# A change to a kernel

A Trainium2 kernel in Tile. Each change is traced through the code before it is run; then its result is given, and at the end why.

## The inputs

From the reference program:

~~~python
D_MODEL = 1024
BATCH = 1
SEQ = 512
DEPTH = 2
DEC_BATCH = 8
DEC_SEQ = 8
PAST_LEN = 2048
PAGE_SIZE = 128
N_A_LAYERS = DEPTH // 2
N_B_LAYERS = DEPTH - N_A_LAYERS
EXPAND = 2
D_INNER = EXPAND * D_MODEL
A_HEAD_K = 128
A_HEADS = D_INNER // A_HEAD_K
A_HEAD_V = D_INNER // A_HEADS
A_CHUNK = 32
B_HEAD_DIM = 64
B_HEADS = D_INNER // B_HEAD_DIM
B_KV_HEADS = B_HEADS // 8
B_GROUP = B_HEADS // B_KV_HEADS
WINDOW = 128
KV_WIDTH = 2 * B_KV_HEADS * B_HEAD_DIM
EPS = 1e-6
F32 = jnp.float32
kernel_name = 'yoco_hgrn2_swa_sink_step'
_drawn_inputs = setup_inputs
def setup_inputs(seed: int = 0) -> dict:
    key = jax.random.key(seed)
    ks = jax.random.split(key, 17)
    nrm = lambda k, shape, s=1.0: s * jax.random.normal(k, shape, F32)
    wb = min(WINDOW, PAST_LEN)
    return {
        'x_prompt': nrm(ks[0], (BATCH, SEQ, D_MODEL)),
        'x_sample': nrm(ks[1], (DEC_BATCH, DEC_SEQ, D_MODEL)),
        'state_hgrn': nrm(ks[2], (N_A_LAYERS, DEC_BATCH, A_HEADS, A_HEAD_K, A_HEAD_V), 0.3),
        'cache_kv_window': nrm(ks[3], (DEC_BATCH, wb, 2, B_KV_HEADS, B_HEAD_DIM)),
        'w_in_a': nrm(ks[4], (N_A_LAYERS, D_MODEL, 4 * D_INNER), D_MODEL ** -0.5),
        'w_out_a': nrm(ks[5], (N_A_LAYERS, D_INNER, D_MODEL), D_INNER ** -0.5),
        'norm_a': 1.0 + nrm(ks[6], (N_A_LAYERS, D_MODEL), 0.02),
        'onorm_a': 1.0 + nrm(ks[7], (N_A_LAYERS, A_HEAD_V), 0.02),
        'lower_bounds_a': 1.0 + nrm(ks[8], (N_A_LAYERS, D_INNER), 0.5),
        'norm_kv': 1.0 + nrm(ks[9], (D_MODEL,), 0.02),
        'w_kv': nrm(ks[10], (D_MODEL, KV_WIDTH), D_MODEL ** -0.5),
        'w_in_b': nrm(ks[11], (N_B_LAYERS, D_MODEL, 2 * D_INNER), D_MODEL ** -0.5),
        'w_out_b': nrm(ks[12], (N_B_LAYERS, D_INNER, D_MODEL), D_INNER ** -0.5),
        'norm_b': 1.0 + nrm(ks[13], (N_B_LAYERS, D_MODEL), 0.02),
        'sinks_b': nrm(ks[14], (N_B_LAYERS, B_HEADS)),
        'norm_f': 1.0 + nrm(ks[15], (D_MODEL,), 0.02),
    }
def setup_inputs(seed=0):
    import zlib
    import numpy as np
    out = dict(_drawn_inputs(seed))
    spreads = {}
    factors = {'state_hgrn': 2.936,
     'onorm_a': 5.14,
     'norm_kv': 2.845,
     'norm_b': 8.0,
     'sinks_b': 7.788,
     'norm_f': 2.846}
    for name, (base, spread) in spreads.items():
        noise = np.random.default_rng([zlib.crc32(name.encode()), seed]).standard_normal(out[name].shape)
        drawn = base * np.exp(spread * noise) if base else spread * noise
        out[name] = jnp.asarray(drawn.astype(out[name].dtype))
    for name, factor in factors.items():
        out[name] = (out[name] * factor).astype(out[name].dtype)
    return out
~~~

## The kernel

This version passes the check below. Parts that the changes do not touch are left out, as marked.

~~~python
import itertools
import math
from contextlib import ExitStack
import concourse.bass as bass
import concourse.tile as tile
from concourse import mybir
from concourse._compat import with_exitstack
from concourse.masks import make_identity
F32 = mybir.dt.float32
F32R = mybir.dt.float32r
I32 = mybir.dt.int32
U8 = mybir.dt.uint8
# ... lines 13 to 15 left out
P = 128
D = 1024
KT = D // P
LP = 512
DB = 8
DL = 8
LS = DB * DL
T = LP + LS
HN = T // 2
DI = 2048
NH = 16
NC = LP // P
NHB = 32
HD = 64
NG = 4
EPS = 1e-6
NEG = -1e30
CLAMP = 20.0
# ... lines 34 to 41 stand in the diff
SUM_POOL = (1, 2, 3, 4, 5)
FILL = 2
# ... lines 44 to 51 stand in the diff
    a = t if isinstance(t, bass.AP) else t[:, :]
    pd = a.ap[0]
    return bass.AP(
        tensor=a.tensor,
        offset=a.offset + p0 * pd[0] + off,
        ap=[[pd[0], pd[1] if np_ is None else np_]] + [list(d) for d in dims],
    )
@with_exitstack
# ... lines 60 to 84 left out
):
    nc = tc.nc
    act, dve, pool, pe, sp = nc.scalar, nc.vector, nc.gpsimd, nc.tensor, nc.sync
    act.preload_act_table_set("natural_log_exp_and_others")
    cst = ctx.enter_context(tc.tile_pool(name="cst", bufs=1))
    wts = ctx.enter_context(tc.tile_pool(name="wts", bufs=2))
    res = ctx.enter_context(tc.tile_pool(name="res", bufs=1))
    pactx = ctx.enter_context(ExitStack())
    ps = {
        "m": pactx.enter_context(tc.tile_pool(name="psm", bufs=2, space=PSUM)),
        "x": pactx.enter_context(tc.tile_pool(name="psx", bufs=4, space=PSUM)),
    }
    def misc(name):
        return ps["x"].tile([P, 512], F32, tag="x", name=name)
    def main(name):
        return ps["m"].tile([P, 2, 512], F32, tag="m", name=name)
    def half(name):
        return ps["m"].tile([P, 512], F32, tag="m", name=name)
    def early(by=EARLY):
        return tc.high_priority(offset=by)
    ident = cst.tile([P, P], F32, name="ident")
# ... lines 106 to 142 left out
    pv = misc("pv")
    pe.transpose(pv[:, :64], vecs, ident[:64, :64])
# ... lines 145 to 147 left out
        r, _ = vcol[name]
        return vT[:, r + i : r + i + 1]
    hT = res.tile([P, KT, T], F32, name="hT")
    xhi = res.tile([P, KT, T], F32R, name="xhi")
    xlo = res.tile([P, KT, T], F32R, name="xlo")
    def split_weights(src, name, parts=None):
        n = src.shape[1] * src.shape[2]
        raw = wts.tile([P, 1024], F32, tag="raw", name=f"raw_{name}", bufs=3)
# ... lines 156 to 176 stand in the diff
            for k in kts:
                for j in js:
                    pe.matmul(
                        pm[:, j, :HN],
                        w[:, k * width + c0 : k * width + c0 + P],
                        x(k, j),
                        start=n == 0 and k == kts[0],
                        stop=n == 2 and k == kts[-1],
                    )
            if n < 2:
                yield
    def merged(steps, chunks, ns, nc_):
        done = k = 0
        for ask in steps:
            k += ask is None
            while done * ns < k * nc_ or done < (ask or 0):
                next(chunks, None)
                done += 1
        for _ in chunks:
            pass
    def xview(t):
        return lambda k, j: t[:, k, j * HN : (j + 1) * HN]
    def ps2(pm):
        return pm[:, :, :HN]
    def s2(t):
        return t.rearrange("p (j n) -> p j n", j=2)
    ssq = cst.tile([P, 5], F32, name="ssq")
    for i in range(5):
        n = P if i < 4 else LS
# ... lines 206 to 208 left out
        if i in SQ_DVE:
            dve.tensor_tensor_reduce(junk[:n], xts[i][:n], xts[i][:n], 1.0, 0.0, ALU.mult, ALU.add, accum_out=q)
        else:
            act.activation(junk[:n], xts[i][:n], AF.Square, accum_out=q)
        act.activation(q, q, AF.Ln, bias=eps_c[:n], scale=1.0 / D)
        act.activation(q, q, AF.Exp, scale=-0.5)
# ... lines 215 to 226 left out
    def residual(i):
# ... lines 228 to 230 left out
        for c in range(2):
            pt = misc(f"pr{i}_{c}").rearrange("p (k t) -> p k t", k=4)[:, :, :n]
# ... lines 233 to 256 left out
    si = cst.tile([P, P], I32, name="si")
    ti = cst.tile([P, P], I32, name="ti")
    pool.iota(si, [[0, P]], base=0, channel_multiplier=1)
    pool.iota(ti, [[1, P]], base=0, channel_multiplier=0)
    m_hi = cst.tile([P, P], F32, name="m_hi")
    levels = {hh: cst.tile([P, P], U8, name=f"m{hh}u") for hh in (8, 0)}
    with tc.tile_pool(name="mtp", bufs=1) as mtp:
# ... lines 264 to 279 left out
    pool.iota(bi, [[0, 4]], base=0, channel_multiplier=1)
# ... lines 281 to 284 left out
    def out_product(w_out, k0, ogs):
        nk = len(ogs)
        wd = 256 if nk > 2 else 512
        for mc in range(D // wd):
            src = w_out[0, k0 * P : (k0 + nk) * P, mc * wd : (mc + 1) * wd].rearrange("(k p) c -> p k c", p=P)
            whi, wlo = split_weights(src, f"o{k0}_{mc}")
            for c in range(wd // P):
                m = mc * (wd // P) + c
                pm = main(f"po{k0}_{m}")
                for _ in product(
# ... lines 295 to 299 left out
                    width=wd,
                    c0=c * P,
# ... lines 302 to 308 left out
    def out_scaled(w_out, k0, ogs, gname, one):
        nk = len(ogs)
        wd = 256 if nk > 2 else 512
        for mc in range(D // wd):
            src = w_out[0, k0 * P : (k0 + nk) * P, mc * wd : (mc + 1) * wd].rearrange("(k p) c -> p k c", p=P)
# ... lines 314 to 341 left out
    def out_last(w_out, k0, ogs, each, between):
        nk = len(ogs)
        wd = 1024 // nk
        ws = []
        for mc in range(nk):
            src = w_out[0, k0 * P : (k0 + nk) * P, mc * wd : (mc + 1) * wd].rearrange("(k p) c -> p k c", p=P)
            parts = [view(x, [[1, 1024]], off=1024 * mc) for x in (xhi[:, 0, :], xlo[:, 0, :])]
            ws.append(split_weights(src, f"o{k0}_{mc}", parts))
        for j in range(2):
            for m in range(KT):
                pm = half(f"pz{k0}_{j}_{m}")
                product_half(pm, *ws[m * P // wd], lambda k: ogs[k], j, wd, m * P % wd, nk)
                h1 = hT[:, m, j * HN : (j + 1) * HN]
                with tc.high_priority(offset=BOOST):
                    dve.tensor_add(h1, h1, pm[:, :HN])
                    each(j, m)
                between(j, m)
# ... lines 359 to 371 left out
        act.activation(rt, rt, AF.Exp, scale=-0.5)
# ... lines 373 to 381 left out
    with ExitStack() as actx:
        wk = actx.enter_context(tc.tile_pool(name="wk", bufs=1))
        ogp = actx.enter_context(tc.tile_pool(name="ogp", bufs=5))
        per = actx.enter_context(tc.tile_pool(name="per", bufs=1))
# ... lines 386 to 388 left out
        dve.memset(view(rmask, [[8, 8], [1, 1]], off=LP), 0.0)
# ... lines 390 to 512 left out
        def head_rec(h, st, outs):
# ... lines 514 to 559 left out
            KL = wk.tile([P, 2, T], F32, tag="KL", name=f"KL{h}", bufs=1)
# ... lines 561 to 634 left out
            ks = wk.tile([P, 2 * P], F32R, tag="ks", name=f"ks{h}", bufs=1)
# ... lines 636 to 676 left out
            po = misc(f"poT{h}")
# ... lines 678 to 683 left out
            rs = wk.tile([P, 5], F32, tag="rs", name=f"rs{h}", bufs=2)
# ... lines 685 to 723 left out
            oh = ogp.tile([P, T], F32R, tag="oh", name=f"oh{h}")
            ol = ogp.tile([P, T], F32R, tag="ol", name=f"ol{h}")
# ... lines 726 to 728 left out
        def woven(steps, chunks, n):
            done = 0
# ... lines 731 to 737 left out
        st = {}
        for _ in head_main(0, st):
            pass
        for h in range(NH):
            nxt, chunks, n = {}, [], 0
# ... lines 743 to 746 left out
            if h + 1 < NH:
                chunks.append(head_main(h + 1, nxt))
                n += 12
            else:
                chunks.append(out_product(w_out_a, NH - 4, outs[:FILL]))
                n += 8
            woven(head_rec(h, st, outs), itertools.chain(*chunks), n)
            for i in ((0, 1), (2,), (3,), (4,))[h] if h < 4 else ():
                residual(i)
            st = nxt
        out_scaled(w_out_a, NH - 4 + FILL, outs[FILL:], "norm_kv", tt)
        pactx.close()
        ps["m"] = ctx.enter_context(tc.tile_pool(name="psmb", bufs=PSMB, space=PSUM))
# ... lines 760 to 772 stand in the diff
        for bp in range(1, 4):
            dve.tensor_copy(smask[:, bp, :P], smask[:, 0, :P])
        c7 = tb.tile([P, LS], I32, name="c7")
        cb = tb.tile([P, LS], I32, name="cb")
        pb6 = tb.tile([P, LS], I32, name="pb6")
        fut = tb.tile([P, LS], F32, name="fut")
        dve.tensor_scalar(c7, ti[:, :LS], 7, None, ALU.bitwise_and)
        dve.tensor_scalar(cb, ti[:, :LS], 3, None, ALU.logical_shift_right)
        dve.tensor_scalar(pb6, si[:, :LS], 6, None, ALU.logical_shift_right)
        dve.tensor_tensor(fut, c7, pi7[:, :LS], ALU.is_gt)
        for bp in range(4):
            o = smask[:, bp, P:]
            dve.tensor_tensor(o, cb, pb6, ALU.not_equal)
            dve.tensor_tensor(o, o, fut, ALU.max)
            if bp < 3:
                dve.tensor_scalar(pb6, pb6, 2, None, ALU.add)
        dve.tensor_scalar(smask, smask, NEG, None, ALU.mult)
# ... lines 790 to 797 stand in the diff
        ph8 = per.tile([P, 8], I32, name="ph8")
        dve.tensor_scalar(ph8, si[:, :8], 3, None, ALU.logical_shift_right)
        dve.tensor_scalar(ph8, ph8, 7, None, ALU.bitwise_and)
        dve.tensor_tensor(smk8, ph8, ti[:, :8], ALU.is_equal)
        s8 = per.tile([P, NG, 8], F32, name="s8")
        dve.tensor_tensor(s8, snk.rearrange("p (g h) -> p g h", h=8), view(smk8, [[0, NG], [1, 8]]), ALU.mult)
        dve.tensor_reduce(snr, s8, mybir.AxisListType.X, ALU.add)
        dve.tensor_scalar(nsnr, snr, -1.0, None, ALU.mult)
        ckv = cache_kv_window.rearrange("b s k g d -> s b k (g d)")
        def load_cache(c):
            ck = wts.tile([P, 1024], F32, tag="raw", name=f"ck{c}", bufs=3).rearrange("p (b n) -> p b n", b=DB)
            sp.dma_start(ck, ckv[:, :, 0, c * P : (c + 1) * P])
            cv = per.tile([P, DB, P], F32, tag="cv", name=f"cv{c}", bufs=1)
            sp.dma_start(cv, ckv[:, :, 1, c * P : (c + 1) * P])
            kcT = per.tile([P, DB, P], F32, tag="kcT", name=f"kcT{c}", bufs=1)
            for b2 in range(2):
                pt = misc(f"pkc{c}_{b2}")
                for q in range(4):
# ... lines 816 to 830 stand in the diff
            return xhi[:, k, :], xlo[:, k, :]
        ab = bctx.enter_context(tc.tile_pool(name="ab", bufs=1))
        with tc.tile_pool(name="kvx", bufs=1) as kvx:
            kvo = kvx.tile([P, 512], F32, name="kvo")
            kvs = kvx.tile([LS, 512], F32, name="kvs")
            kvw = [w_kv[:, c * P : (c + 1) * P].rearrange("(k p) c -> p k c", p=P) for c in range(4)]
            kfs = []
            for c0 in range(0, 4, 2):
                ws = [split_weights(kvw[c], f"kv{c}") for c in (c0, c0 + 1)]
                kf = [kvx.tile([P, T], F32, tag=f"kf{c % 2}", name=f"kf{c}", bufs=2) for c in (c0, c0 + 1)]
                for j in range(2):
                    for c in range(2):
                        pm = half(f"pkv{c0 + c}_{j}")
                        product_half(pm, *ws[c], bx, j)
                        if c0 == 0 and c == 0:
# ... lines 846 to 857 left out
            for c in range(4):
                kf = kfs[c]
                if c < 2:
                    for gi in range(2):
                        g = 2 * c + gi
                        r0 = slice(64 * gi, 64 * gi + 64)
                        for s in range(2):
                            o0 = slice(64 * s, 64 * s + 64)
                            act.copy(KDh[o0, g, :], kf[r0, :LP])
                        same, other = r0, slice(64 - 64 * gi, 128 - 64 * gi)
                        for o0 in (same, other):
                            dve.tensor_tensor(KDl[o0, g, :], kf[r0, :LP], KDh[r0, g, :].bitcast(F32), ALU.subtract)
                    act.copy(kS[:, c, :], kf[:, LP:])
                    pt = misc(f"pkw{c}")
                    pe.transpose(pt[:, :P], kf[:, LP - P : LP], ident)
                    pe.transpose(pt[:LS, P : 2 * P], kf[:, LP:], ident)
                    dve.tensor_copy(kvo[:, c * P : (c + 1) * P], pt[:, :P])
                    dve.tensor_copy(kvs[:, c * P : (c + 1) * P], pt[:LS, P : 2 * P])
                else:
                    g0 = 2 * (c - 2)
                    pt = misc(f"pvw{c}")
# ... lines 879 to 889 stand in the diff
                    dve.tensor_copy(kvs[:, c * P : (c + 1) * P], pt2[:LS, :P])
            dve.tensor_copy(vS, kvs[:, 256:])
            with tc.issue_after(kfi.ins):
                act.dma_start(co[:, : P - DL, :], ci[:, DL:, :])
            sp.dma_start(kvw_prompt[0].rearrange("s k g d -> s (k g d)"), kvo)
            for bb in range(DB):
                sp.dma_start(co[bb, P - DL :, :], kvs[bb * DL : (bb + 1) * DL, :])
# ... lines 897 to 981 stand in the diff
            def first(bp):
                nm = f"s{g}_{bp}"
                ps = misc(f"sc{nm}")
                for e in range(2):
                    bb = 2 * bp + e
                    rows = slice(64 * e, 64 * e + 64)
                    q = Qs[gr, bb, :, :].rearrange("p h i -> p (h i)")
                    pe.matmul(ps[rows, :P], q, kcT[gr, bb, :], start=True, stop=True)
                    pe.matmul(ps[rows, P:192], q, kS[gr, g // 2, :], start=True, stop=True)
                Pt = ab.tile([P, 192], F32, tag="Ps", name=f"P{nm}", bufs=2)
                st = ab.tile([P, 4], F32, tag="sts", name=f"st{nm}", bufs=2)
                dve.tensor_tensor_reduce(
                    Pt, ps[:, :192], smask[:, bp, :], 0.125, NEG, ALU.add, ALU.max, accum_out=st[:, 0:1]
                )
                dve.scalar_tensor_tensor(st[:, 0:1], st[:, 0:1], -1.0, nsnr[:, g : g + 1], ALU.mult, ALU.min)
                act.activation(st[:, 1:2], snr[:, g : g + 1], AF.Exp, bias=st[:, 0:1])
# ... lines 998 to 1002 left out
            def second(bp, Pt):
                nm = f"s{g}_{bp}"
                pt = misc(f"pt{nm}")
# ... lines 1006 to 1011 left out
            def third(bp, pT):
                cs = slice(64 * (g % 2), 64 * (g % 2) + 64)
                for e in range(2):
# ... lines 1015 to 1017 left out
                    pe.matmul(
                        o, vS[:, 64 * g : 64 * g + 64], pT[:LS, 1, 64 * e : 64 * e + 64], start=False, stop=True
                    )
            Pts, pTs = {}, {}
            for t in range(6):
                if t < 4:
                    Pts[t] = first(t)
                if 0 <= t - 1 < 4:
                    pTs[t - 1] = second(t - 1, Pts.pop(t - 1))
                yield
                if 0 <= t - 2:
                    third(t - 2, pTs.pop(t - 2))
            oS = ab.tile([P, 4, LS], F32, tag="oS", name=f"oS{g}", bufs=1)
            for par in range(2):
                act.copy(
                    oS[64 * par : 64 * par + 64, :, :].rearrange("p m (b i) -> p m b i", i=8),
                    view(po[:64, :], [[16, 4], [64, 8], [1, 8]], off=8 * par),
                )
            dve.tensor_mul(oS, oS, sgS)
            for q, (oh, ol) in enumerate(heads[4 * g : 4 * g + 4]):
                act.copy(oh[:, LP:], oS[:, q, :])
                dve.tensor_tensor(ol[:, LP:], oS[:, q, :], oh[:, LP:].bitcast(F32), ALU.subtract)
        def queries(i, Qs, QS):
            g, pp = i // 2, i % 2
            gr = slice(64 * (g % 2), 64 * (g % 2) + 64)
            hv = [slice(64 * par, 64 * par + 64) for par in range(2)]
            for pr in range(2):
                m = 2 * i + pr
# ... lines 1046 to 1066 stand in the diff
            g, pp = i // 2, i % 2
            for pr in range(2):
                m = 2 * i + pr
                c = DI + m * P
                w = split_weights(w_in_b[0, :, c : c + P].rearrange("(k p) c -> p k c", p=P), f"bg{m}")
                for j in range(2):
                    pm = half(f"pbg{m}_{j}")
                    product_half(pm, *w, bx, j)
                    n = min(HN, LP - j * HN)
                    with early(EARLYB):
                        act.copy(sgt[:, pr, j * HN : j * HN + n], pm[:, :n])
                        if j == 1:
                            dve.tensor_copy(sgS[:, 2 * pp + pr, :], pm[:, n:HN])
                    if j == 1:
                        silu(sgt[:, pr, :], ab.tile([P, LP], F32, tag="lb", name=f"lb{m}", bufs=1))
                        if pp == 1 and pr == 1:
                            silu(sgS, ab.tile([P, 4, LS], F32, tag="oS", name=f"lbs{g}", bufs=1))
                    yield
        def out_halves(w_out, k0, ogs):
            nk = len(ogs)
            for mc in range(2):
                src = w_out[0, k0 * P : (k0 + nk) * P, mc * 512 : (mc + 1) * 512].rearrange("(k p) c -> p k c", p=P)
                w = split_weights(src, f"o{k0}_{mc}")
                for c in range(4):
                    m = 4 * mc + c
                    for j in range(2):
                        pm = half(f"po{k0}_{m}_{j}")
                        product_half(pm, *w, lambda k: ogs[k], j, 512, c * P, nk)
                        h1 = hT[:, m, j * HN : (j + 1) * HN]
                        with early(EARLYB):
                            dve.tensor_add(h1, h1, pm[:, :HN])
                    if c % 2:
                        yield
        def silu(x, l):
            act.activation(l, x, AF.Abs)
            act.activation(l, l, AF.Exp, scale=-1.0)
            act.activation(l, l, AF.Ln, bias=1.0)
            dve.scalar_tensor_tensor(l, x, 0.0, l, ALU.min, ALU.subtract)
            act.activation(l, l, AF.Exp)
            dve.tensor_mul(x, x, l)
        def new_group(g):
# ... lines 1108 to 1172 stand in the diff
        sql, hgl = [
            per.tile([P, DB, P], F32, tag=t, name=n, bufs=1).rearrange("p a b -> p (a b)")[:, :T]
            for t, n in (("cv", "sql"), ("kcT", "hgl"))
        ]
        def rows(i):
            return slice(i * P, i * P + P) if i < 4 else slice(LP, T)
        def turn(i, k):
            if k % 4 == 0:
                pys[i, k // 4] = half(f"py{i}_{k}") if (i, k) == (4, 4) else misc(f"py{i}_{k}")
            n = P if i < 4 else LS
            src = hgl if k == KT - 1 else hT[:, k, :]
            pe.transpose(pys[i, k // 4][:n, k % 4 * P : (k % 4 + 1) * P], src[:, rows(i)], ident)
        def each(j, m):
            r = slice(j * HN, (j + 1) * HN)
            h1 = hT[:, m, r]
# ... lines 1188 to 1190 left out
            else:
                sq = (
                    ab.tile([P, LP], F32, tag="lb", name=f"fsq{j}_{m}", bufs=1)[:, :HN] if m < KT - 1 else sql[:, r]
# ... lines 1194 to 1201 left out
        def finish(j):
# ... lines 1203 to 1214 left out
            for i in tiles[j]:
                n = P if i < 4 else LS
                rc = rtok[:n, i : i + 1]
                yt = (
                    wts.tile([P, D], F32, tag="raw", name=f"yt{i}", bufs=3)
                    if j
                    else ab.tile([P, D], F32, tag="P", name=f"yt{i}", bufs=2)
                )
                act.activation(yt[:n, :512], pys[i, 0][:n, :], AF.Copy, scale=rc)
                dve.tensor_scalar(yt[:n, 512:], pys[i, 1][:n, :], rc, None, ALU.mult)
                sp.dma_start(tokens(i, (y_prompt, y_sample)), yt[:n, :])
        def between(j, m):
            if j and m == LAG0:
                finish(0)
            if j:
                for k in range(m - LAG, (m if m == KT - 1 else m - LAG) + 1):
                    if k >= 0:
                        for i in tiles[1]:
# ... lines 1233 to 1239 stand in the diff
    "state_hgrn",
    "cache_kv_window",
    "w_in_a",
    "w_out_a",
    "norm_a",
    "onorm_a",
    "lower_bounds_a",
    "norm_kv",
    "w_kv",
    "w_in_b",
    "w_out_b",
    "norm_b",
    "sinks_b",
# ... lines 1253 to 1262 left out
def kernel(**inputs):
# ... lines 1264 to 1270 left out
    for name in _INS:
        a = _np.ascontiguousarray(inputs[name])
        arrays[f"in_{name}_dram"] = a
        args.append(nc.dram_tensor(f"in_{name}_dram", a.shape, _mybir.dt.from_np(a.dtype), kind="ExternalInput").ap())
    for i, (shape, dtype) in enumerate(_OUTS):
        dt = _mybir.dt.from_np(_np.dtype(dtype))
        args.append(nc.dram_tensor(f"out_{i}_dram", shape, dt, kind="ExternalOutput").ap())
# ... lines 1278 to 1281 left out
~~~

## The check

Each version is built for the chip and then run in the instruction-level simulator with its race detector on. The run must end, and the outputs must be finite and agree with the reference within bounds. A version can fail by a data race, a semaphore race, a deadlock, NaN or inf, wrong values, a read of memory that it has not written, or a refusal by the build. The simulator fills memory that was never written with NaN and refuses most reads of bytes that still belong to an earlier tile. Tile gives a tile its slot at its first write; tiles of one tag take their slots in the order in which the code first writes them, while other ready work may be reordered; a deadlock over slots is found when the kernel is built.

## Change 1, to the kernel above

~~~diff
--- before.py
+++ after.py
@@ -34,8 +34,11 @@
 SHIFT = 2.0 ** 14
 TINY = 2.0 ** -62
 LO_DVE = 3
+LO_B = 0
+LOB = 'b'
+OL_POOL = False
 EARLY = 100
-EARLYB = 100
+EARLYB = 0
 EARLYI = 400
 BOOST = 800
 SQ_DVE = ()
@@ -44,8 +47,14 @@
 PSMB = 4
 ASK = (3, 4, 5, 6, 7, 8, 10)
 VB = 1
-EXTRA = 3
+EXTRA = 4
 LAG = 2
+W = 192
+STEPS = 150
+SAMPLE = (3, 6, 9, 11, 13, 15)
+VD = 1
+LOWB = 1
+GATE_POOL = False
 LAG0 = 1
 NORM_POOL = (3,)
 def view(t, dims, off=0, p0=0, np_=None):
@@ -156,21 +165,23 @@
         sp.dma_start(raw[:, :n].rearrange("p (a c) -> p a c", a=src.shape[1]), src)
         hi, lo = parts or [wts.tile([P, 1024], F32R, tag=t, name=f"{t}_{name}") for t in ("whi", "wlo")]
         act.copy(hi[:, :n], raw[:, :n])
-        c = n * LO_DVE // 8
+        c = n * (LO_B if name[0] in LOB else LO_DVE) // 8
         for eng, r in ((dve, slice(0, c)), (pool, slice(c, n))):
             if r.start < r.stop:
                 eng.tensor_tensor(lo[:, r], raw[:, r], hi[:, r].bitcast(F32), ALU.subtract)
         return hi, lo
-    def product_half(pm, whi, wlo, x, j, width=P, c0=0, nk=KT):
+    def product_cols(pm, whi, wlo, x, c0, c1, width=P, w0=0, nk=KT):
         terms = [(k, w, i) for w, i in ((whi, 0), (whi, 1), (wlo, 0)) for k in range(nk)]
         for n, (k, w, i) in enumerate(terms):
             pe.matmul(
-                pm[:, :HN],
-                w[:, k * width + c0 : k * width + c0 + P],
-                x(k)[i][:, j * HN : (j + 1) * HN],
+                pm[:, : c1 - c0],
+                w[:, k * width + w0 : k * width + w0 + P],
+                x(k)[i][:, c0:c1],
                 start=n == 0,
                 stop=n == len(terms) - 1,
             )
+    def product_half(pm, whi, wlo, x, j, width=P, w0=0, nk=KT):
+        product_cols(pm, whi, wlo, x, j * HN, (j + 1) * HN, width, w0, nk)
     def product(pm, whi, wlo, xh, xl, width=P, c0=0, js=(0, 1), kts=range(KT)):
         kts = list(kts)
         for n, (w, x) in enumerate(((whi, xh), (whi, xl), (wlo, xh))):
@@ -760,13 +771,21 @@
         ps["x"] = ctx.enter_context(tc.tile_pool(name="psxb", bufs=8 - PSMB, space=PSUM))
     with ExitStack() as bctx:
         per = bctx.enter_context(tc.tile_pool(name="perb", bufs=1))
-        amask = per.tile([P, 2, P], F32, name="amask")
-        dve.tensor_tensor(amask[:, 0, :], ti, si, ALU.is_lt)
-        dve.tensor_tensor(amask[:, 1, :], ti, si, ALU.is_gt)
-        dve.tensor_scalar(amask, amask, NEG, None, ALU.mult)
+        amask = per.tile([P, W], F32, name="amask")
         smask = per.tile([P, 4, 192], F32, name="smask")
         tmpb = tc.tile_pool(name="tmpb", bufs=1)
         tb = tmpb.__enter__()
+        jx = tb.tile([P, W], I32, name="jx")
+        ix = tb.tile([P, W], I32, name="ix")
+        far = tb.tile([P, W], F32, name="far")
+        pool.iota(jx, [[1, W]], base=0, channel_multiplier=0)
+        pool.iota(ix, [[0, W]], base=0, channel_multiplier=1)
+        dve.tensor_scalar(ix, ix, 63, None, ALU.bitwise_and)
+        dve.tensor_tensor(amask, jx, ix, ALU.is_lt)
+        dve.tensor_scalar(ix, ix, P, None, ALU.add)
+        dve.tensor_tensor(far, jx, ix, ALU.is_gt)
+        dve.tensor_tensor(amask, amask, far, ALU.max)
+        dve.tensor_scalar(amask, amask, NEG, None, ALU.mult)
         pi7 = tb.tile([P, P], I32, name="pi7")
         dve.tensor_scalar(pi7, si, 7, None, ALU.bitwise_and)
         dve.tensor_tensor(smask[:, 0, :P], ti, pi7, ALU.is_lt)
@@ -790,8 +809,12 @@
         tmpb.__exit__(None, None, None)
         snk = per.tile([P, NHB], F32, name="snk")
         sp.dma_start(snk, bass.AP(tensor=sinks_b.tensor, offset=sinks_b.offset, ap=[[0, P], [1, NHB]]))
-        nsnk = per.tile([P, NHB], F32, name="nsnk")
-        dve.tensor_scalar(nsnk, snk, -1.0, None, ALU.mult)
+        snk2 = per.tile([P, NH], F32, name="snk2")
+        for par in range(2):
+            src = bass.AP(tensor=sinks_b.tensor, offset=sinks_b.offset + par, ap=[[0, 64], [2, NH]])
+            sp.dma_start(snk2[64 * par : 64 * par + 64, :], src)
+        nsnk2 = per.tile([P, NH], F32, name="nsnk2")
+        dve.tensor_scalar(nsnk2, snk2, -1.0, None, ALU.mult)
         snr = per.tile([P, NG], F32, name="snr")
         nsnr = per.tile([P, NG], F32, name="nsnr")
         smk8 = per.tile([P, 8], F32, name="smk8")
@@ -816,15 +839,12 @@
                     pe.transpose(pt[:, q * P : (q + 1) * P], ck[:, b2 * 4 + q, :], ident)
                 act.copy(kcT[:, 4 * b2 : 4 * b2 + 4, :], pt.rearrange("p (b s) -> p b s", b=4))
             return kcT, cv
-        cache = load_cache(0)
+        caches = [load_cache(0)]
         ci = cache_kv_window.rearrange("b s k g d -> b s (k g d)")
         co = kvw_sample.rearrange("b s k g d -> b s (k g d)")
         KDh = per.tile([P, NG, LP], F32R, name="KDh")
         KDl = per.tile([P, NG, LP], F32R, name="KDl")
-        Vh = per.tile([P, NC, 576], F32R, name="Vh")
-        Vl = per.tile([P, NC, 576], F32R, name="Vl")
-        for t in (Vh, Vl):
-            pool.memset(t.bitcast(F32), 0.0)
+        Vc = per.tile([P, NC, NG, P], F32R, name="Vc")
         kS = per.tile([P, 2, LS], F32, name="kS")
         vS = per.tile([LS, 256], F32, name="vS")
         def bx(k):
@@ -879,11 +899,9 @@
                     for n in range(NC):
                         pe.transpose(pt[:, n * P : (n + 1) * P], kf[:, n * P : (n + 1) * P], ident)
                     pt4 = pt.rearrange("p (n g d) -> p n g d", n=NC, g=2)
-                    for gi in range(2):
-                        act.copy(Vh[:, :, (g0 + gi) * P + 64 : (g0 + gi + 1) * P], pt4[:, :, gi, :])
-                        dve.tensor_tensor(
-                            Vl[:, :, (g0 + gi) * P + 64 : (g0 + gi + 1) * P], pt4[:, :, gi, :], Vh[:, :, (g0 + gi) * P + 64 : (g0 + gi + 1) * P].bitcast(F32), ALU.subtract
-                        )
+                    hi = Vc[:, :, g0 : g0 + 2, :64]
+                    act.copy(hi, pt4)
+                    dve.tensor_tensor(Vc[:, :, g0 : g0 + 2, 64:], pt4, hi.bitcast(F32), ALU.subtract)
                     dve.tensor_copy(kvo[:, c * P : (c + 1) * P], pt[:, 3 * P :])
                     pt2 = misc(f"pvs{c}")
                     pe.transpose(pt2[:LS, :P], kf[:, LP:], ident)
@@ -897,85 +915,97 @@
         ogp = bctx.enter_context(tc.tile_pool(name="ogb", bufs=4))
         def scores(g, pp, n, QS, Ps):
             nm = f"{g}_{pp}_{n}"
-            k0 = 1 if n == 0 else 0
-            Pt = ab.tile([P, 4, 2, P], F32, tag="P", name=f"P{nm}", bufs=2)
+            Pt = ab.tile([P, 2, 2, W], F32, tag="P", name=f"P{nm}", bufs=2)
             Ps[n] = Pt
             st = ab.tile([P, 16], F32, tag="st", name=f"st{nm}", bufs=3)
+            k0 = [P, 64] if n == 0 else [0, 0]
             for pr in range(2):
-                sc = misc(f"sc{nm}_{pr}").rearrange("p (h b s) -> p h b s", h=2, b=2)
-                for par in range(2):
-                    a = pr * 2 + par
-                    o = sc[:, par, k0:, :]
-                    ks = slice((n - 1 + k0) * P, (n + 1) * P)
-                    lt = QS[pr][par][:, n * P : (n + 1) * P]
-                    pe.matmul(o, lt, KDh[:, g, ks], start=True, stop=False)
-                    pe.matmul(o, lt, KDl[:, g, ks], start=False, stop=True)
-                for par in range(2):
-                    a = pr * 2 + par
-                    o = sc[:, par, k0:, :]
+                sc = misc(f"sc{nm}_{pr}")[:, : 2 * W].rearrange("p (h s) -> p h s", h=2)
+                for hf in range(2):
+                    t0 = n * P + 64 * hf
+                    ks = slice(t0 - P + k0[hf], t0 + 64)
+                    for q, kk in enumerate((KDh, KDl)):
+                        pe.matmul(
+                            sc[:, hf, k0[hf] :], QS[pr][:, 2 * n + hf, :], kk[:, g, ks], start=q == 0, stop=q == 1
+                        )
+                for hf in range(2):
                     dve.tensor_tensor_reduce(
-                        Pt[:, a, k0:, :],
-                        o,
-                        amask[:, k0:, :],
+                        Pt[:, pr, hf, k0[hf] :],
+                        sc[:, hf, k0[hf] :],
+                        amask[:, k0[hf] :],
                         0.125,
                         NEG,
                         ALU.add,
                         ALU.max,
-                        accum_out=st[:, a : a + 1],
+                        accum_out=st[:, 2 * pr + hf : 2 * pr + hf + 1],
                     )
                 yield
-            hs = slice(8 * g + 4 * pp, 8 * g + 4 * pp + 4)
-            mx, es, sm = st[:, 0:4], st[:, 4:8], st[:, 8:12]
-            dve.scalar_tensor_tensor(mx, mx, -1.0, nsnk[:, hs], ALU.mult, ALU.min)
-            dve.tensor_add(es, snk[:, hs], mx)
+            m0 = 4 * g + 2 * pp
+            mx, es, sm = [st[:, 4 * i : 4 * i + 4] for i in range(3)]
+            def by_pairs(t):
+                return view(t, [[1, 2], [0, 2]], off=m0)
+            def two(t):
+                return t.rearrange("p (a b) -> p a b", a=2)
+            dve.scalar_tensor_tensor(two(mx), two(mx), -1.0, by_pairs(nsnk2), ALU.mult, ALU.min)
+            dve.tensor_tensor(two(es), two(mx), by_pairs(snk2), ALU.add)
             act.activation(es, es, AF.Exp)
             for a in range(4):
-                act.activation(
-                    Pt[:, a, k0:, :],
-                    Pt[:, a, k0:, :],
-                    AF.Exp,
-                    bias=st[:, a : a + 1],
-                    accum_out=st[:, 8 + a : 9 + a],
-                )
+                x = Pt[:, a // 2, a % 2, k0[a % 2] :]
+                act.activation(x, x, AF.Exp, bias=st[:, a : a + 1], accum_out=st[:, 8 + a : 9 + a])
             dve.tensor_add(sm, sm, es)
             dve.reciprocal(sm, sm)
             for a in range(4):
-                dve.tensor_scalar(Pt[:, a, k0:, :], Pt[:, a, k0:, :], st[:, 8 + a : 9 + a], None, ALU.mult)
+                x = Pt[:, a // 2, a % 2, k0[a % 2] :]
+                dve.tensor_scalar(x, x, st[:, 8 + a : 9 + a], None, ALU.mult)
         def turned(g, pp, n, Pt):
             nm = f"{g}_{pp}_{n}"
-            k0 = 1 if n == 0 else 0
-            parts = []
-            for kb in range(k0, 2):
-                pt = misc(f"ptr{nm}_{kb}")
-                for a in range(4):
-                    pr, par = a // 2, a % 2
-                    c0 = (par * 2 + pr) * P
-                    pe.transpose(pt[:, c0 : c0 + P], Pt[:, a, kb, :], ident)
-                ph = ab.tile([P, 512], F32R, tag="ph", name=f"ph{nm}_{kb}", bufs=2)
-                pl = ab.tile([P, 512], F32R, tag="pl", name=f"pl{nm}_{kb}", bufs=2)
-                act.copy(ph, pt)
-                dve.tensor_tensor(pl, pt, ph.bitcast(F32), ALU.subtract)
-                parts.append((kb, ph, pl))
-            return parts
-        def weighted(g, pp, n, parts, sgt):
+            P2 = Pt.rearrange("p a h s -> p a (h s)")
+            own = range(1 if n == 0 else 0, 2)
+            pt = misc(f"ptr{nm}")
+            pm = misc(f"ptm{nm}")
+            for pr in range(2):
+                for i in own:
+                    pe.transpose(pt[:, i * 256 + pr * P : i * 256 + pr * P + P], P2[:, pr, i * 256 : i * 256 + P], ident)
+            w = 64 * len(own)
+            for pr in range(2):
+                pe.transpose(pm[:w, pr * P : (pr + 1) * P], P2[:, pr, P : P + w], ident)
+            r = slice(256 * own[0], 512)
+            ph = ab.tile([P, 512], F32R, tag="ph", name=f"ph{nm}", bufs=2)
+            pl = ab.tile([P, 512], F32R, tag="pl", name=f"pl{nm}", bufs=2)
+            act.copy(ph[:, r], pt[:, r])
+            dve.tensor_tensor(pl[:, r], pt[:, r], ph[:, r].bitcast(F32), ALU.subtract)
+            pk = ab.tile([P, 2, 256], F32R, tag="pk", name=f"pk{nm}", bufs=2)
+            for i in range(len(own)):
+                o = slice(64 * i, 64 * i + 64)
+                act.copy(pk[o, i, :], pm[o, :256])
+            for i in range(len(own)):
+                o, u = slice(64 * i, 64 * i + 64), slice(64 - 64 * i, 128 - 64 * i)
+                dve.tensor_tensor(pk[u, i, :], pm[o, :256], pk[o, i, :].bitcast(F32), ALU.subtract)
+            return ph, pl, pk
+        def weighted(g, pp, n, parts, sgt, Vd):
             nm = f"{g}_{pp}_{n}"
-            k0 = 1 if n == 0 else 0
+            ph, pl, pk = parts
             pav = misc(f"pav{nm}")
-            for kb, ph, pl in parts:
-                blk = n - 1 + kb
-                for par in range(2):
-                    cols = slice(g * P + 64 - 64 * par, g * P + 192 - 64 * par)
-                    rs = slice(par * 256, par * 256 + 256)
-                    for q, (v, p_) in enumerate(((Vh, ph), (Vl, ph), (Vh, pl))):
-                        pe.matmul(
-                            pav[:, :256],
-                            v[:, blk, cols],
-                            p_[:, rs],
-                            start=kb == k0 and par == 0 and q == 0,
-                            stop=kb == 1 and par == 1 and q == 2,
-                        )
+            for hf in range(2):
+                blk = n - 1 + hf
+                r = slice(256 * hf, 256 * hf + 256)
+                terms = []
+                if blk >= 0:
+                    terms = [(Vc[:, blk, g, :], ph[:, r]), (Vc[:, blk, g, :], pl[:, r])]
+                if n - hf >= 0:
+                    terms.append((Vd[:, hf, n - hf, :], pk[:, hf, :]))
+                for q, (v, p_) in enumerate(terms):
+                    pe.matmul(pav[:, r], v, p_, start=q == 0, stop=q == len(terms) - 1)
+            low = ab.tile([64, 512], F32, tag="low", name=f"low{nm}", bufs=LOWB)
+            act.copy(low, pav[64:, :])
+            o = ab.tile([P, 2, P], F32, tag="ao", name=f"ao{nm}", bufs=LOWB)
+            for par in range(2):
+                a, b = [view(x, [[P, 2], [256, 2], [1, 64]], off=64 * par) for x in (pav[:64, :], low[:, :])]
+                dve.tensor_tensor(
+                    o[64 * par : 64 * par + 64, :, :].rearrange("p a (h q) -> p a h q", h=2), a, b, ALU.add
+                )
             r = slice(n * P, (n + 1) * P)
-            dve.tensor_mul(sgt[:, :, r], pav[:, :256].rearrange("p (a t) -> p a t", a=2), sgt[:, :, r])
+            (pool if GATE_POOL else dve).tensor_tensor(sgt[:, :, r], o, sgt[:, :, r], ALU.mult)
         def attend_sample(g, heads, Qs, sgS, kcT, cv):
             gr = slice(64 * (g % 2), 64 * (g % 2) + 64)
             po = misc(f"pso{g}")
@@ -1046,21 +1076,24 @@
                 w = split_weights(w_in_b[0, :, m * P : (m + 1) * P].rearrange("(k p) c -> p k c", p=P), f"bq{m}")
                 for j in range(2):
                     pm = half(f"pbq{m}_{j}")
-                    product_half(pm, *w, bx, j)
-                    n = min(HN, LP - j * HN)
-                    cs = slice(j * HN, j * HN + n)
-                    Q = QS[pr]
+                    c0, c1 = ((0, 256), (256, T))[j]
+                    product_cols(pm, *w, bx, c0, c1)
+                    n = 256
+                    Q = QS[pr][:, 4 * j : 4 * j + 4, :].rearrange("p b (a q) -> p a b q", a=2)
+                    pq = pm[:, :n].rearrange("p (b q) -> p b q", b=4)
                     with early(EARLYB):
                         for par in range(2):
-                            act.copy(Q[par][hv[par], cs], pm[hv[par], :n])
+                            act.copy(Q[hv[par], par, :, :], pq[hv[par]])
                         for par in range(2):
                             a, o = hv[par], hv[1 - par]
-                            dve.tensor_tensor(Q[par][o, cs], pm[a, :n], Q[par][a, cs].bitcast(F32), ALU.subtract)
+                            dve.tensor_tensor(
+                                Q[o, par, :, :], pq[a], Q[a, par, :, :].bitcast(F32), ALU.subtract
+                            )
                         if j == 1:
                             for par in range(2):
                                 dve.tensor_copy(
                                     Qs[gr, :, 4 * pp + 2 * pr + par, :],
-                                    pm[hv[par], n:HN].rearrange("p (b i) -> p b i", i=8),
+                                    pm[hv[par], n : n + LS].rearrange("p (b i) -> p b i", i=8),
                                 )
                     yield
         def gates(i, sgS, sgt):
@@ -1108,65 +1141,86 @@
             Qs = ab.tile([P, DB, 8, DL], F32, tag="Qs", name=f"Qs{g}", bufs=2)
             sgS = ab.tile([P, 4, LS], F32, tag="sgS", name=f"sgS{g}", bufs=2)
             return Qs, sgS
-        def attention(g, pp, QS, sgt):
-            Ps, ts = {}, {}
-            for t in range(NC + 2):
-                if t < NC:
-                    yield from scores(g, pp, t, QS, Ps)
-                if t == 2:
-                    yield 4
-                if 0 <= t - 2:
-                    weighted(g, pp, t - 2, ts.pop(t - 2), sgt)
-                    yield
-                if 0 <= t - 1 < NC:
-                    ts[t - 1] = turned(g, pp, t - 1, Ps.pop(t - 1))
-                    yield
+        def twice(g):
+            Vd = ab.tile([P, 2, NC, P], F32R, tag="Vd", name=f"Vd{g}", bufs=VD)
+            for i in range(2):
+                src = Vc[64 * i : 64 * i + 64, :, g, :].bitcast(F32)
+                for o in range(2):
+                    pool.tensor_copy(Vd[64 * o : 64 * o + 64, i, :, :], src)
+            return Vd
+        made, spun = [], []
+        def attention(i, ends):
+            g, pp = i // 2, i % 2
+            yield ends["q", i]
+            for n in range(NC):
+                Ps = {}
+                yield from scores(g, pp, n, Qn[i], Ps)
+                if n == 2:
+                    yield ends["g", i]
+                yield from behind()
+                made.append((i, n, Ps[n]))
+        def behind():
+            if spun:
+                k, b, parts = spun.pop()
+                weighted(k // 2, k % 2, b, parts, sgts[k], Vd[k // 2])
+                if b == NC - 1:
+                    heads.extend(split_out(k, sgts[k]))
+                    if k % 2 and k + 1 < n_units:
+                        Vd.append(twice(k // 2 + 1))
+                yield
+            if made:
+                k, b, Pt = made.pop()
+                spun.append((k, b, turned(k // 2, k % 2, b, Pt)))
+                yield
         def split_out(i, sgt):
             out = []
             for pr in range(2):
                 oh, ol = [ogp.tile([P, T], F32R, tag=t, name=f"{t}b{i}_{pr}") for t in ("oh", "ol")]
                 act.copy(oh[:, :LP], sgt[:, pr, :])
-                dve.tensor_tensor(ol[:, :LP], sgt[:, pr, :], oh[:, :LP].bitcast(F32), ALU.subtract)
+                (pool if OL_POOL else dve).tensor_tensor(ol[:, :LP], sgt[:, pr, :], oh[:, :LP].bitcast(F32), ALU.subtract)
                 out.append((oh, ol))
             return out
         def new_queries(i):
             return [
-                [ab.tile([P, LP], F32R, tag=f"QS{pr}{par}", name=f"QS{i}_{pr}{par}", bufs=2) for par in range(2)]
-                for pr in range(2)
+                ab.tile([P, 2 * NC, P], F32R, tag=f"QS{pr}", name=f"QS{i}_{pr}", bufs=2) for pr in range(2)
             ]
         n_units = 2 * NG
-        grps = [new_group(0)]
-        Qn = new_queries(0)
-        heads = []
-        for _ in queries(0, grps[0][0], Qn):
+        grps, Qn, sgts, heads, Vd = [], {}, {}, [], [twice(0)]
+        def steps(ends):
+            late = iter(())
+            for i in range(n_units):
+                for n, ask in enumerate(attention(i, ends)):
+                    yield ask
+                    if n in SAMPLE:
+                        yield from itertools.islice(late, 1)
+                yield from late
+                if i == 4:
+                    caches.append(load_cache(1))
+                if i % 2:
+                    late = attend_sample(i // 2, heads, *grps[i // 2], *caches[-1])
+            for _ in range(2):
+                yield from behind()
+            yield from late
+        def part(kind, i):
+            if kind == "q":
+                if i % 2 == 0:
+                    grps.append(new_group(i // 2))
+                Qn[i] = new_queries(i)
+                yield from queries(i, grps[i // 2][0], Qn[i])
+            elif kind == "g":
+                sgts[i] = ab.tile([P, 2, LP], F32, tag="sgt", name=f"sgt{i}", bufs=2)
+                yield from gates(i, grps[i // 2][1], sgts[i])
+            else:
+                yield from out_halves(w_out_b, 2 * i, heads[2 * i : 2 * i + 2])
+        order = [("g", 0)]
+        for i in range(1, n_units):
+            order += ([("o", i - 2)] if i > 1 else []) + [("q", i), ("g", i)]
+        order += [("o", i) for i in range(n_units - 2, n_units - 1)]
+        ends = {p: 4 * n + 4 for n, p in enumerate(order)}
+        ends["q", 0] = 0
+        for _ in part("q", 0):
             pass
-        late = ()
-        for i in range(n_units):
-            g, pp = i // 2, i % 2
-            Q, sgt = Qn, ab.tile([P, 2, LP], F32, tag="sgt", name=f"sgt{i}", bufs=2)
-            chunks = [gates(i, grps[g][1], sgt)]
-            if i + 1 < n_units:
-                if pp == 1:
-                    grps.append(new_group(g + 1))
-                Qn = new_queries(i + 1)
-                chunks.append(queries(i + 1, grps[(i + 1) // 2][0], Qn))
-            if i >= 2:
-                chunks.append(out_halves(w_out_b, 2 * (i - 2), heads[2 * (i - 2) : 2 * (i - 2) + 2]))
-            steps = [late, attention(g, pp, Q, sgt)]
-            ns = 16
-            if pp == 1:
-                late = attend_sample(g, heads, *grps[g], *cache)
-                n = EXTRA if i + 1 < n_units else 6
-                steps.append(itertools.islice(late, n))
-                ns += n
-            elif g:
-                ns += 6 - EXTRA
-            merged(itertools.chain(*steps), itertools.chain(*chunks), ns, 4 * len(chunks))
-            heads += split_out(i, sgt)
-            if i == 4:
-                cache = load_cache(1)
-        for _ in late:
-            pass
+        merged(steps(ends), itertools.chain(*[part(*p) for p in order]), STEPS, 4 * len(order))
         rtok = ab.tile([P, 8], F32, name="rtok")
         tiles = {0: (0, 1), 1: (2, 3, 4)}
         pys = {}
@@ -1233,7 +1287,7 @@
                             turn(i, k)
             if j and m == KT - 1:
                 finish(1)
-        out_last(w_out_b, 4 * NG - 4, heads[4 * NG - 4 :], each, between)
+        out_last(w_out_b, 4 * NG - 2, heads[4 * NG - 2 :], each, between)
 _INS = [
     "x_prompt",
     "x_sample",
~~~

### Trace

1. Hunks in order.
- Constants: `EARLYB` 0, `LO_B` 0, `W = 192`, `STEPS = 150`, `SAMPLE`, `VD`, `LOWB`.
- `split_weights`: for "b…" names the low part goes wholly to pool. `product_cols` takes a column range.
- `amask` becomes [P,192], with temporaries `jx`, `ix`, `far`.
- `snk2`, `nsnk2` [P,16] replace `nsnk`; two DMAs write the halves.
- `caches` is a list; `Vc` [P,4,4,128] replaces `Vh`, `Vl` and their memset.
- The kv phase writes `Vc`, high in columns :64 and low in 64:.
- `scores`, `turned`, `weighted`: half-blocks of 64 queries and 192 keys; new tags pk, low, ao; a second PSUM tile `ptm`.
- `queries`: column ranges 0:256 and 256:576, `QS` tiles [P,8,P].
- The unit loop becomes one `merged(steps(ends), chain(parts), 150, 4 * len(order))`.
- `out_last` takes k0 = 14 and `heads[14:]`.

2. `split_weights` at `LO_B = 0`: c = 0, so the dve slice is empty and pool does 0:n. It reads SBUF `raw` and `hi` and writes SBUF, which pool may do.

3. Mask. `ix & 63` is the query q in a half-block. Blocked is j < q or j > q+128. Keys start at t0-128, so key j ≤ q+128 is causal and j ≥ q is the window of 128. This is the same band as `ti < si` on the older block and `ti > si` on the newer. The mask closes.

4. Sinks. Row half `par`, column m holds sink 2m+par; `m0 = 4g + 2pp` is the first pair and `by_pairs` repeats each pair over hf. The entries of `st` are 2pr+hf, which match. Both halves of `snk2` are written before the negation.

5. `scores`, n = 0: k0 = [128, 64]. hf 0 takes keys 0:64 in columns 128:192; hf 1 takes keys 0:128 in columns 64:192. For n = 2, hf 1: t0 = 320, keys 192:384, 192 columns. A row of `sc` is 384 fp32, inside one bank. The two groups have disjoint columns and each finishes before the next starts, so clearing bits harms nothing.

6. `turned`. P2 row = hf*192+s. For n ≥ 1, columns 0:128 are hf 0 on block n-1, 256:384 hf 1 on block n, and 128:256 the two middle parts. At n = 0, w = 64, only 128:192 and 256:384 are read, and both were written by `tensor_tensor_reduce`. `pk[:, 0]` gets rows 0:64 high and rows 64:128 low; at n = 0 `pk[:, 1]` stays unwritten. Does `weighted` read it? For hf 1, n - hf = -1 fails `if n - hf >= 0`, and for hf 0 blk = -1 fails. Neither unwritten part is read.

7. `weighted`. `Vd[:, 0, n]` is the first half of block n in both row halves, matching the key halves of `pk[:, 0]`; `Vd[:, 1, n-1]` is the second half of n-1. The output rows :64 are from V high, 64: from V low, and `low` plus `pav[:64]` adds them. The add has one PSUM and one SBUF input. The final multiply has two SBUF inputs both starting at partition 0. Operands are legal.

8. `queries`. j = 1 gives 320 columns: 256 prompt columns and 64 sample columns at n = 256. `Q` covers blocks 4j:4j+4, fully written by high and low copies over both row halves.

9. Order of parts. g0 = 0, q1 = 1, g1 = 2, o0 = 3, q2 = 4, g2 = 5, o1 = 6, q3 = 7, g3 = 8, …, o6 = 21; 22 parts, 88 chunks. Each of `queries`, `gates`, `out_halves` yields 4 times. Hence `ends["q", 2]` = 20, and o0 is chunks 12 to 15.

10. Do heads 0 and 1 exist when o0 starts? Unit 0 gives k = 13: eight from `scores`, and 0, 1, 2, 2 from `behind`. Unit 1, n = 0 adds four (k = 17); n = 1 adds two scores, then `weighted(0, …, 3)` and `heads.extend(split_out(0, …))` before the yield that gives k = 20. At k = 20 the pace is 20*88/150 = 11.7, so 12 chunks are done; the ask `ends["g", 1]` is also 12. Chunk 12 runs at k = 21, when `heads[0:2]` has two entries. The tiles exist.

11. Are those tiles full then? `split_out` writes only `oh[:, :LP]` and `ol[:, :LP]`, columns 0:512 of 576. Columns 512:576 are written only by the end of `attend_sample`: `act.copy(oh[:, LP:], oS[:, q, :])` and the `ol[:, LP:]` subtract.

12. What does o0 read? `product_half(pm, *w, lambda k: ogs[k], j, 512, c * P, nk)` with j = 1 passes columns 288:576 to `product_cols`, and `x(k)[i][:, c0:c1]` is the moving operand for both oh and ol. It includes 512:576.

13. When is `attend_sample(0)` issued? `late = attend_sample(...)` is set after unit 1's attention. Its first step comes in unit 2 at n = 3 of `enumerate`, and its tail, with the writes, only after six yields, in `yield from late` at the end of unit 2. The first item of unit 2 is `yield ends["q", 2]` = 20, which makes `merged` run chunks up to 20, so all of o0. So the code writes the o0 reads before even the first instruction of `attend_sample(0)`.

14. Could Tile place the later write in front of the read? Dependencies follow the accesses in program order: here a read followed by a write, which holds the write back. Could the old code's slots hold useful bytes? `ogb` is a fresh pool with 4 buffers per tag, and heads 0 and 1 are its first tiles; no printed line writes 512:576 under those names. The old loop put `late` first in the steps of unit 2 and `out_halves` last among its chunks, an order now gone.

15. A later trip: o2 is part 9, before q4 (part 10, `ends` = 44), forced at the start of unit 4, while `attend_sample(1)` starts in unit 4. The same gap exists for every even o. For o1, `heads[2:4]`: its chunks 24 to 27 are within the ask `ends["q", 3]` = 32 at unit 3's start; by the end of unit 2 the pace at k = 51 is 29.9, so o1 also runs during unit 2 before the tail of `late`. It reads unwritten columns too.

16. The remaining places. `out_last`: nk = 2, wd = 512, two pieces of 1024, rows 14*P to 16*P, fine. `load_cache(1)` follows unit 4's `yield from late`, so group 1 has finished with cache 0. Space: `Vh` and `Vl` free 18432 bytes; `Vc` 8192, `Vd` 4096, `pk` 4096, `low` 2048 and `ao` 1024 take 19456. Growth is about 1 KiB; the full total cannot be formed.

17. Weighing. A space refusal is possible but nothing printed shows it. The read of `oh[:, 512:576]` and `ol[:, 512:576]` before any write is in program order, so it happens on every schedule. The forecast is that the check stops at the first j = 1 matmul of o0, reading columns that its tile never had written.

Verdict before the run: it reads memory that it has not written, or goes out of bounds (chance of passing: 4 in 100).

### Result

The version read memory that it had not written, or went out of bounds.

~~~text
RuntimeError: Attempt to read data for sbuf tensor ohb0_0_9939 (id: 1036) accessed memory that's potentially conflicting with
  - ol12_7173 (line 736, id: 755)
  - kvs_8726 (line 855, id: 933)
~~~

## Trying a fix

Step 13 found it: `ohb0_0` is `heads[0]`'s high tile, whose unwritten columns 512:576 still carry bytes of `ol12` and `kvs`. Every `out_halves` part must follow its group's whole `attend_sample`, `("o", 6)` included, and the safe order also puts it before the `split_out` that reuses its slots, where one does.

~~~diff
--- before.py
+++ after.py
@@ -51,5 +51,5 @@
 LAG = 2
 W = 192
-STEPS = 150
+STEPS = 240
 SAMPLE = (3, 6, 9, 11, 13, 15)
 VD = 1
@@ -1199,4 +1199,5 @@
                 if i % 2:
                     late = attend_sample(i // 2, heads, *grps[i // 2], *caches[-1])
+            yield ends["o", n_units - 3]
             for _ in range(2):
                 yield from behind()
@@ -1215,5 +1216,5 @@
         order = [("g", 0)]
         for i in range(1, n_units):
-            order += ([("o", i - 2)] if i > 1 else []) + [("q", i), ("g", i)]
+            order += [("q", i), ("g", i)] + ([("o", i - 2)] if i > 1 else [])
         order += [("o", i) for i in range(n_units - 2, n_units - 1)]
         ends = {p: 4 * n + 4 for n, p in enumerate(order)}
~~~

Part o0 becomes chunks 20 to 23. Unit 2 ends at k = 51, where pace 51*88/240 is 18.7; the ask of `("g", 2)` stops at 20, and `("q", 3)` asks 28 in unit 3. Part o6 starts at chunk 84, beyond 152*88/240 = 55.7. The added ask of 84 puts o5 before `split_out(7)`. No space is added. A later hidden fault or slot conflict remains possible but less likely. Chance of passing: 82 in 100.

The patched version passed the check.

The run confirms the reordered parts, `STEPS = 240` and the added ask together, on the simulator, not on a chip; no run tested a hunk alone. This cures the fault: by the counts every `out_halves` part, o1, o3 and o5 too, now stands after its group's whole `attend_sample`. For `("o", 6)` no `split_out` follows to reuse its slots, so it may run last. Given up in code order is the spreading by pace: from q2 to o5 the asks alone bring in the parts, in bursts, and o6 runs after the last step.

## Why change 1 failed

A list entry makes a tile exist, not its columns: the read and its later writer stand in program order, so Tile's dependency holds back the write and supplies nothing to the read. Before the change the place of `late` ahead of `out_halves` supplied it.

A chip would give wrong values (not run): the code lets the matmuls take leftover bytes, and `dve.tensor_add(h1, h1, pm[:, :HN])` adds the product to the sample columns of `hT`.

The trace in hindsight. The forecast was right. Steps 10 to 12 decided it, with the order in step 13. Step 13 is false in one part: "makes `merged` run chunks up to 20, so all of o0". The pace finishes o0 at k = 26 (26·88 = 2288 > 15·150 = 2250), in unit 1. Unit 2 starts at k = 29 with 18 chunks done, and the ask of 20 adds two. The conclusion about o0 stands. Step 15 names the start of unit 4 for o2, but the pace finishes its chunks 36 to 39 at k = 67 (67·88 = 5896 > 39·150 = 5850), at the end of unit 3; it still reads before `attend_sample(1)` starts. Step 14's "no printed line writes 512:576 under those names" is true only of writes ahead of the read, since the tail of `attend_sample` writes those columns later. Step 16 left the space total open; the version was built and ran as far as the read. The further early reads of step 15 fit the counts but were not reached by that run. The patched version keeps the parts behind the samples by pace and asks alone; no line tests that the columns are filled, so another `STEPS` or order needs a new count.

To carry over. When product chunks are reordered against the steps that make their operands, check for each tile that every column range read has been written by then, not only that its list entry exists; here 512:576 had a separate, later writer.
